# Two-layer trunk of gated linear attention, latent attention and mixture of experts

A Trainium2 kernel in Tile, and a series of changes to it. Each change is traced through the code, then its result is given.

Each of the two layers runs `mixer`, which combines gated linear attention with latent softmax attention, and then `moe`, which sends tokens to 16 experts with 64 places each. Weights arrive by DMA under named tags; `todo`, `atodo`, `free`, `blocked` and `held` decide at trace time which part goes into which tag, and most tags have one slot. `wunit` splits each block of 512 weight columns into a high and a low part for the matmuls, and calls `tick()`, which advances the generators in `aside`: `ada_steps`, which computes modulation vectors on GpSimd and VectorE, and `chain`, which normalises the linear attention output into `oah` and `oal`. Tokens beyond an expert's 64 places are handled by `overflow`, a conditional block that calls `spill`. Semaphores follow from the traced accesses, so a read is ordered after a write only if the code makes the write first, and a tile's slot passes on after its last access.

## The kernel

This version passes the check below. Parts that the changes do not touch are left out, as marked.

~~~python
from contextlib import ExitStack
import numpy as np
import concourse.bass as bass
import concourse.tile as tile
from concourse import mybir
from concourse._compat import with_exitstack
F32 = mybir.dt.float32
F32R = mybir.dt.float32r
U8 = mybir.dt.uint8
BF16 = mybir.dt.bfloat16
I32 = mybir.dt.int32
AF = mybir.ActivationFunctionType
ALU = mybir.AluOpType
AX = mybir.AxisListType
ENG = mybir.EngineType
P = 128
T = 256
NT = T // P
D = 1024
J = D // P
DEPTH = 2
EPS = 1e-6
HEADS = 4
LEVELS = (1, 2, 4, 8, 16, 32, 64)
MH = 8
NOPE = 64
ROPE = 32
DQK = NOPE + ROPE
MV = 64
QL = 384
KVL = 256
E = 16
NG = 4
CAP = 64
F = 512
FJ = F // P
IN_COLS = 4768
C_Q, C_F, C_V, C_HG, C_CQ, C_KV, C_KR, C_G = 0, 512, 1024, 1536, 2048, 2432, 2688, 2720
N_LAT = QL + KVL + ROPE
NW = 4
SEC = 8192
HALF = SEC // 2
QUART = SEC // 4
QD = D // 4
BIG = 1e30
MAGIC = 12582912.0
INV2PI = 0.15915494309189535
PI2_A, PI2_B, PI2_C = 6.28125, 0.0019350051879882812, 3.019916e-07
PI_F = 3.1415925
_VEC = [("ident", P), ("iota", CAP), ("mb", 64), ("swap", P), ("inv", 1), ("sgn", 1), ("four", 1), ("lt4", 16),
# ... lines 51 to 53 left out
_AT = {}
for _n, _w in _VEC:
    _AT[_n] = (sum(w for m, w in _VEC[:len(_AT)]), _w)
N_VEC = sum(w for _, w in _VEC)
N_MSK = P * (len(LEVELS) + 2)
SECTIONS = ("qf", "vg", "ga", "gb", "br", "out")
def _constants():
# ... lines 61 to 63 left out
    c["iota"] = np.tile(1 + np.arange(CAP), (P, 1))
# ... lines 65 to 72 left out
    c["lt4"] = np.tile((k[None, :] < k[:, None]).reshape(1, 16), (P, 1))
# ... lines 74 to 79 left out
def _rows(w, lead=0):
    *a, r, n = w.shape
    k = r // P
    w = w.reshape(*a, k, P, n)
    return np.moveaxis(w, -2, -3)
def _lay_out(v):
    parts, msk = _constants()
    def cols(a):
        a = a.reshape(-1, P)
        return a.T
# ... lines 90 to 98 left out
    def pick(*spans):
        return np.concatenate([w_in[..., a:b] for a, b in spans], axis=-1)
# ... lines 101 to 122 left out
def _ap(t, dims):
    return bass.AP(tensor=t.tensor, offset=t.offset, ap=[t.ap[0]] + [list(d) for d in dims])
@with_exitstack
def trunk(ctx: ExitStack, tc: tile.TileContext, x, pos, vec_in, msk_in, lat_in, wb, wq_in, wkv_in, ada_in, we,
# ... lines 127 to 129 left out
    one = ctx.enter_context(tc.tile_pool(name="one", bufs=1))
    wk = ctx.enter_context(tc.tile_pool(name="wk", bufs=1))
    ps = ctx.enter_context(tc.tile_pool(name="ps", bufs=8, space=bass.MemoryType.PSUM))
    uid = [0]
    def nm(s):
        uid[0] += 1
        return f"{s}_{uid[0]}"
    def bank():
        return ps.tile([P, 512], F32, tag="bank", name=nm("bank"))
    def t2(name, shape=None, dt=F32):
        return wk.tile(shape or [P, 2, T], dt, tag="t2", bufs=6, name=nm(name))
    def solo(tag, shape, dt=F32):
        return wk.tile(shape, dt, tag=tag, bufs=1, name=nm(tag))
    def mm(o, l, r, start, stop):
        pe.matmul(o, l, r, start=start, stop=stop)
# ... lines 145 to 149 left out
    def fetch(key, tag, src, at=0, cuts=1):
        assert tag in free, (key, tag)
        free.discard(tag)
        n = src.shape[-1]
        t = wk.tile([P, size[tag]], F32, tag=tag, bufs=1, name=nm("_".join(map(str, key)) + tag))
        o = t if len(src.shape) == 2 else t.rearrange("p (q n) -> p q n", n=n)
        for c in range(cuts):
            c = slice(c * n // cuts, (c + 1) * n // cuts)
            nc.sync.dma_start(o[..., c], src[..., c])
        held.setdefault(key, []).append((at, t, tag))
    vec = one.tile([P, N_VEC], F32, name="vec")
    nc.sync.dma_start(vec, vec_in)
    def v_(name, i=0, n=None):
        o, w = _AT[name]
        return vec[:, o + i:o + (i + n if n else w)]
    xT = one.tile([P, J, T], F32, name="xT")
    nc.sync.dma_start(xT, x)
    posi = solo("vm", [P, T], I32)
    nc.sync.dma_start(posi, bass.AP(tensor=pos.tensor, offset=pos.offset, ap=[[0, P], [1, T]]))
    msk = one.tile([P, len(LEVELS) + 1, P], U8, name="msk")
    ident, swap = v_("ident"), v_("swap")
    first = [(1, wk.tile([P, HALF], F32, tag="C0", bufs=1, name="sc1a"), 0),
             (1, wk.tile([P, HALF], F32, tag="C1", bufs=1, name="sc1b"), 2),
             (0, wk.tile([P, HALF], F32, tag="x0", bufs=1, name="sh1a"), 0),
             (0, wk.tile([P, HALF], F32, tag="x1", bufs=1, name="sh1b"), 2)]
    for i, t, q in first:
        cuts = 2 if (i, q) == (0, 2) else 1
        for c in range(cuts):
            o, n = t.rearrange("p (q n) -> p q n", q=2), 2 // cuts
            nc.sync.dma_start(o[:, c:c + n], ada_in[0, i, q + c:q + c + n].rearrange("q p n -> p q n"))
    ada_at = {0: [(0, 2), (0, 3), (0, 4), (0, 5), (1, 0), (1, 1)], 1: [(1, 2), (1, 3), (1, 4), (1, 5)]}
    todo, atodo, layer = [], [], [-1]
    for l in range(DEPTH):
        todo.append([("sec", l, n, h) for n in ("lat",) + SECTIONS for h in range(2)])
        todo.append([("moe", l, p, i, h) for p in range(E // 2) for i in range(3) for h in range(2)
                     if (p, i, h) != (0, 0, 1)])
    def issue():
        while todo and not todo[0]:
            todo.pop(0)
        for n, part in enumerate(todo[:2]):
            while part:
                key = part[0]
                if key[0] == "sec":
                    tags = ("A0", "A1", "B0") if key[2] in ("lat", "qf") else ("A0", "A1")
                elif key[1] > layer[0] or n and todo[0] and (todo[0][0][0] == "moe" or todo[0][0][2] in ("lat", "qf")):
                    break
                else:
                    tags = ("B0", "B1", "C0", "C1", "x0", "x1") + (() if n and todo[0] else ("A0", "A1"))
                s = [t for t in tags if t in free and t not in blocked]
                if not s:
                    break
                part.pop(0)
                if key[0] == "sec":
                    _, l, name, h = key
                    fetch(key, s[0], lat_in[l, h] if name == "lat" else wb[l, SECTIONS.index(name), h])
                else:
                    _, l, p, i, h = key
                    fetch(key[:4], s[0], we[l, p, i][:, h * HALF:(h + 1) * HALF], h * HALF,
                          cuts=2 if p == E // 2 - 1 else 1)
            if part and part[0][0] == "moe":
                break
        while atodo:
            key = atodo[0]
            tags = ("r0", "r1") if len(atodo) % 2 else ("B1",)
            if not free.issuperset(tags):
                break
            for n, t in enumerate(tags):
                src = ada_in[key[1], key[2], key[3] + n:key[3] + n + 2 // len(tags)].rearrange("q p n -> p q n")
                fetch(key, t, src, n)
            atodo.pop(0)
    def early(l):
        at = HALF
        for t in ("vm", "attn", "r1"):
            free.add(t)
            fetch(("moe", l, 0, 0), t, we[l, 0, 0][:, at:at + size[t]], at)
            at += size[t]
    def take(*key):
        return held[key][0][1]
    def done(*key):
        free.update(tag for _, _, tag in held.pop(key))
        issue()
    def spent(l, p, i, upto):
        keep = []
        for at, t, tag in held["moe", l, p, i]:
            if at + t.shape[1] <= upto:
                free.add(tag)
            else:
                keep.append((at, t, tag))
        held["moe", l, p, i] = keep
        issue()
    def own(*tags):
        for t in tags:
            assert t in free, t
            blocked.add(t)
    def disown(*tags):
        blocked.difference_update(tags)
        issue()
    def section(l, name):
        def cols(k, c):
            w = take("sec", l, name, c // 512).rearrange("p (k n) -> p k n", k=J)
            return w[:, k:k + 4, c % 512:c % 512 + P]
        return cols
    def expert(l, p, i, j, q, c0):
        n = F if i < 2 else D
        o = (2 * j + q) * n + c0
        at, t, _ = max((x for x in held["moe", l, p, i] if x[0] <= o), key=lambda x: x[0])
        return t[:, o - at:o - at + 512]
    ones = one.tile([P, P], F32, name="ones")
    gp.memset(ones, 1.0)
    epsb = one.tile([P, 1], F32, name="epsb")
    gp.memset(epsb, EPS)
    onesb = one.tile([P, P], BF16, name="onesb")
    gp.memset(onesb, 1.0)
    ca = one.tile([P, J], F32, name="ca")
    ac.activation(ca, v_("c"), AF.Silu)
    mod = [one.tile([P, 6, J], F32, name=f"mod{l}") for l in range(DEPTH)]
    def ada_sum(l, s, q, w, part):
        b = bank()
        for j in range(J):
            g = 32 * (j % 4)
            pe.matmul(b[g:g + 32, :QD], ca[:, j:j + 1].to_broadcast([P, 32]), w[:, j * QD:(j + 1) * QD],
                      start=j < 4, stop=j >= 4, tile_position=(0, g))
        ac.copy(part, b[:, :QD])
        return l, s, q, part, v_("four")
    def ada_finish(l, s, q, part, col):
        b = bank()
        for j in range(2):
            mm(b[:, j:j + 1], part[:, j * P:(j + 1) * P], col, True, True)
        ve.tensor_add(mod[l][:, s, 2 * q:2 * q + 2], b[:, :2], v_("adab", (l * 6 + s) * J + 2 * q, 2))
    def ada_steps(sections, cycle, wait):
        last = []
        for _ in range(wait):
            yield
        for l, s, q in ((*a, q) for a in sections for q in (0, 2)):
            we, wo = (t[:, i * QUART:(i + 1) * QUART] for _, t, g in held["ada", l, s, q]
                      for i in range(t.shape[1] // QUART))
            acc = wk.tile([P, 2, QD], F32, tag="acc", bufs=2, name=nm("acc"))
            wj = we.rearrange("p (j n) -> p j n", j=J)
            gp.tensor_tensor(wj, wj, ca.unsqueeze(2).to_broadcast([P, J, QD]), ALU.mult)
            for k in (4, 2, 1):
                k *= QD
                gp.tensor_tensor(we[:, :k] if k > QD else acc[:, 0], we[:, :k], we[:, k:2 * k], ALU.add)
            yield
            for j in range(J):
                wj, cj, a = wo[:, j * QD:(j + 1) * QD], ca[:, j:j + 1], acc[:, 1]
                if j:
                    op = ve.scalar_tensor_tensor(a, wj, cj, a, op0=ALU.mult, op1=ALU.add)
                else:
                    op = ve.tensor_scalar(a, wj, cj, None, op0=ALU.mult)
                tc.keep_in_program_order(op)
                if j % 2:
                    yield
            for a in last:
                ada_finish(*a)
            last = [(l, s, q + i, acc[:, i], ones[:, 0:1]) for i in range(2)]
            for _ in range(cycle - 5):
                yield
            done("ada", l, s, q)
        for a in last:
            ada_finish(*a)
    def warm(col, func=AF.Sqrt):
        w = wk.tile([P, 1], F32, tag="warm", bufs=2, name=nm("warm"))
        ac.activation(w, col, func, bias=epsb, scale=0.0)
    def square_sum(b, q):
        sq = t2("sq")
        ac.activation(sq, xT[:, 2 * q:2 * q + 2, :], AF.Square)
        for i in range(2):
            mm(b[:, :T], ones, sq[:, i, :], q + i == 0, q + i == 4)
    def rstd(b):
        r = t2("rstd", [P, T])
        ac.activation(r, b[:, :T], AF.Sqrt, bias=epsb, scale=1.0 / D)
        ve.reciprocal(r, r)
        return r
    def normed(b):
        r = rstd(b)
        hs = []
        for j in range(0, J, 2):
            hs.append(t2("h"))
            ve.tensor_mul(hs[-1], xT[:, j:j + 2, :], r.unsqueeze(1).to_broadcast([P, 2, T]))
        return hs
    def split(hi, lo, src, eng=ve):
        ac.copy(hi, src)
        eng.tensor_tensor(lo, src, hi, ALU.subtract)
    lb = one.tile([P, 2, HEADS], F32, name="lb")
    oml = one.tile([P, 2, HEADS], F32, name="oml")
    tri = one.tile([P, P], BF16, name="tri")
    cosT = one.tile([P, T], F32, name="cosT")
    sinT = one.tile([P, T], F32, name="sinT")
# ... lines 338 to 369 left out
    def masks():
        trif, mskf = t2("trif", [P, P]), solo("vm", [P, len(LEVELS) + 1, P])
        nc.sync.dma_start(trif, msk_in[:, N_MSK - P:])
        nc.sync.dma_start(mskf, msk_in[:, :N_MSK - P].rearrange("p (n t) -> p n t", t=P))
        gp.tensor_copy(tri, trif)
        gp.tensor_copy(msk, mskf)
    tables()
    b = bank()
    for q in range(4):
        square_sum(b, q)
    hs0 = normed(b)
    last = None
    for i, t, q in first:
        for c in range(2):
            part = wk.tile([P, QD], F32, tag="acc", bufs=2, name=nm("part"))
            part = ada_sum(0, i, q + c, t[:, c * QUART:(c + 1) * QUART], part)
            if last:
                ada_finish(*last)
            last = part
    ada_finish(*last)
    def mixer(l, hs, after):
        own("B1", "C0", "C1", "x0", "x1")
        layer[0] = l
        issue()
        wq, wqr = solo("o9", [P, 3, MH * NOPE]), solo("attn", [P, 3, MH * ROPE])
        n = 3 * MH * NOPE
        nc.sync.dma_start(wq, wq_in[l, :, :n].rearrange("p (k n) -> p k n", k=3))
        nc.sync.dma_start(wqr, wq_in[l, :, n:].rearrange("p (k n) -> p k n", k=3))
        HG, GQ = (wk.tile([P, HALF], F32, tag=t, bufs=1, name=nm(t)) for t in ("C0", "C1"))
        fT, qs, hg, vh = (HG[:, i * 1024:(i + 1) * 1024].rearrange("p (h t) -> p h t", h=HEADS) for i in range(4))
        vhv = HG[:, 3072:4096].rearrange("p (t n) -> p t n", t=NT)
        ga = GQ[:, 0:2048].rearrange("p (j t) -> p j t", j=J)
        wkv = GQ[:, 0:2048].rearrange("p (k n) -> p k n", k=2)
        QK = GQ[:, 2048:4096].rearrange("p (a h t) -> p a h t", a=2, h=HEADS)
        nc.sync.dma_start(wkv, wkv_in[l].rearrange("p (k n) -> p k n", k=2))
        sh1, sc1, g1 = (mod[l][:, s, :] for s in (0, 1, 2))
        hh = solo("hA", [P, J, T], F32R)
        hl = solo("hB", [P, J, T], F32R)
        a = wk.tile([P, J], F32, tag="acol", bufs=2, name=nm("acol"))
        ve.scalar_tensor_tensor(a, sc1, 1.0, v_("n1g", l * J, J), op0=ALU.add, op1=ALU.mult)
        for j, h in zip(range(0, J, 2), hs):
            for i in range(2):
                k = j + i
                ac.activation(hh[:, k, :], h[:, i, :], AF.Identity, bias=sh1[:, k:k + 1], scale=a[:, k:k + 1])
                ve.tensor_scalar(h[:, i, :], h[:, i, :], a[:, k:k + 1], sh1[:, k:k + 1], op0=ALU.mult, op1=ALU.add)
            ve.tensor_tensor(hl[:, j:j + 2, :], h, hh[:, j:j + 2, :], ALU.subtract)
        aside = []
        def tick():
            for g in list(aside):
                if next(g, aside) is aside:
                    aside.remove(g)
        W = solo("x1", [P, NW, 2, 4, P], F32R)
        unit = [0]
        def wunit(src):
            u = unit[0] % NW
            unit[0] += 1
            v = [W[:, u, i] for i in range(2)]
            if src.shape[1] < 4:
                v = [a.rearrange("p k n -> p (k n)").rearrange("p (k n) -> p k n", k=2) for a in v]
            if len(src.shape) == 4:
                split(*(a.rearrange("p k (d n) -> p k d n", d=4) for a in v), src)
            else:
                split(*v, src)
            tick()
            return v
        def product(w, x, k0, o, first, last):
            wh, wl = w
            for k in range(4):
                for q, (a, b) in enumerate(((wh, x[0]), (wh, x[1]), (wl, x[0]))):
                    pe.matmul(o, a[:, k, :], b[:, k0 + k, :], start=first and k == 0 and q == 0,
                              stop=last and k == 3 and q == 2)
        def dense(w, c0, x, o, ks=(0, 4), kx=0):
            for n, k in enumerate(ks):
                product(wunit(w(k, c0)), x, k - kx, o, n == 0, n == len(ks) - 1)
        def pair(w, c0, x, **kw):
            b = bank()
            for i in range(2):
                dense(w, c0 + i * P, x, b[:, i * T:(i + 1) * T], **kw)
            return b
        def gemm(lhs, rhs, n, o):
            for k in range(n):
                mm(o, lhs(k), rhs(k), k == 0, k == n - 1)
        hx = (hh, hl)
        k0 = QL + KVL
        cq = HG[:, 3072:3840].rearrange("p (b t) -> p b t", b=3)
# ... lines 455 to 457 left out
        for k in (0, 4):
            w = take("sec", l, "lat", k // 4)[:, :4 * N_LAT].rearrange("p (k n) -> p k n", k=4)
            for i in range(6):
                if i < 5:
                    src = w[:, :, i * P:(i + 1) * P]
                else:
                    src = w[:, :, k0:k0 + ROPE].unsqueeze(2).to_broadcast([P, 4, 4, ROPE])
                product(wunit(src), hx, k, bs[i][:, :T], k == 0, k == 4)
            done("sec", l, "lat", k // 4)
            if k == 0:
                atodo.extend(("ada", *a, q) for a in ada_at[l] for q in (0, 2))
                issue()
        if l == 0:
            masks()
        aside.append(ada_steps(ada_at[l], *((7, 8) if l == 0 else (9, 4))))
        for i in range(5):
            ac.copy(lat[i], bs[i][:, :T])
        kr = t2("kr")
        ac.copy(kr[:, 0, :], bs[5][:, :T])
        b = bank()
        mm(b[:, :T], swap, kr[:, 0, :], True, True)
        rows = slice(64, 96)
        ve.tensor_mul(kr[rows, 1, :], kr[rows, 0, :], cosT[rows])
        ve.tensor_mul(kr[rows, 0, :], b[rows, :T], sinT[rows])
        ve.tensor_add(kr[rows, 0, :], kr[rows, 0, :], kr[rows, 1, :])
        qkT = solo("x0", [P, 2, MH, T])
        qT, kT = qkT[:, 0], qkT[:, 1]
        ac.copy(kT[rows], kr[rows, 0, :].unsqueeze(1).to_broadcast([32, MH, T]))
        w = section(l, "qf")
        for i in range(2):
# ... lines 488 to 494 left out
        for i in range(5):
            if i in (0, 2, 3):
                sq = t2("lsq")
                n = 1 if i == 2 else 2
                ac.activation(sq[:, :n, :], ckv if i == 3 else cq[:, i:i + n, :], AF.Square)
            mm(b[:, :T] if i < 3 else b[:, T:], ones, sq[:, i % 2 if i < 3 else i - 3, :],
# ... lines 501 to 513 left out
        ve.tensor_scalar(QK[:, 1], fT, -1.0, 1.0, op0=ALU.mult, op1=ALU.add)
        ve.tensor_scalar(qs, qs, P ** -0.5, None, op0=ALU.mult)
        ve.tensor_mul(QK[:, 0], qs, fT)
        rb_, sb_ = bank(), bank()
        for i in range(2):
            gemm(lambda k: wqr[:, k, i * P:(i + 1) * P], lambda k: lat[k], 3, rb_[:, i * T:(i + 1) * T])
        qr = t2("qr")
        ac.copy(qr, rb_)
        mm(sb_, swap, qr, True, True)
        ra, rbt = t2("ra"), t2("rbt")
        ve.tensor_mul(ra, qr, cosT.unsqueeze(1).to_broadcast([P, 2, T]))
        ve.tensor_mul(rbt, sb_.rearrange("p (i t) -> p i t", i=2),
                      sinT.unsqueeze(1).to_broadcast([P, 2, T]))
        for i in range(4):
            q4 = slice(32 * i, 32 * i + 32)
            gp.tensor_tensor(qT[64:96, i::4, :], ra[q4], rbt[q4], ALU.add)
        def up(wt, xs, dst):
            for i in range(2):
                b = bank()
                for h in range(2):
                    n = 2 * i + h
                    gemm(lambda k: wt[:, k, n * P:(n + 1) * P], lambda k: xs[k], len(xs), b[:, h * T:(h + 1) * T])
                for q in range(2):
                    ac.copy(dst[0:64, 4 * i + q:4 * i + q + 3:2, :],
                            b[64 * q:64 * q + 64, :].rearrange("p (h t) -> p h t", h=2))
        tick()
        up(wq, lat[:3], qT)
        tick()
        up(wkv, lat[3:], kT)
        tick()
        vmv = solo("vm", [P, NT, 512])
        for t in range(NT):
            b = bank()
            gemm(lambda k: lat[3 + k][:, t * P:(t + 1) * P], lambda k: wkv[:, k, 512:], 2, b)
            ac.copy(vmv[:, t, :], b)
        attn = solo("attn", [P, NT, HEADS, P])
        ve.memset(attn, 0.0)
        tot = [HG[:, 0:1024]]
        for n in range(6):
            tot.append(HG[:, 2048 - (1024 >> n):2048 - (1024 >> (n + 1))])
        def level_products(n):
            src = [QK[:, 0], QK[:, 1]] if n >= 0 else [qs, QK[:, 1]]
            for t in range(NT):
                b = bank()
                for h in range(HEADS):
                    mm(b[:, h * P:(h + 1) * P], src[1][:, h, t * P:(t + 1) * P],
                       src[0][:, h, t * P:(t + 1) * P], True, True)
                ve.copy_predicated(attn[:, t], msk[:, n + 1, :].unsqueeze(1).to_broadcast([P, HEADS, P]),
                                   b.rearrange("p (h t) -> p h t", h=HEADS))
        def level_update(n):
            m = LEVELS[n]
            nb = HEADS * T // (2 * m)
            v = _ap(QK[:, 0], [[HEADS * T - m, 2], [2 * m, nb], [1, m]])
            v = bass.AP(tensor=v.tensor, offset=v.offset + m, ap=v.ap)
            f = _ap(tot[n], [[1, 2], [2, nb], [0, m]])
            ve.tensor_mul(v, v, f)
            if n < 6:
                ve.tensor_mul(tot[n + 1], tot[n][:, 0::2], tot[n][:, 1::2])
        ob = solo("o9", [P, 2, 4, T], F32R)
        scale = DQK ** -0.5
        def scores(t, hs):
            nk = (t + 1) * P
            b = bank()
            bv = b.rearrange("p (h k) -> p h k", k=nk)
            for i, h in enumerate(hs):
                mm(bv[:, i, :], qT[:96, h, t * P:(t + 1) * P], kT[:96, h, :nk], True, False)
                mm(bv[:, i, nk - 64:], ident, v_("mb"), False, True)
            n = len(hs)
            mx = wk.tile([P, 4], F32, tag="mx", bufs=2, name=nm("mx"))
            sm = wk.tile([P, 4], F32, tag="sm", bufs=2, name=nm("sm"))
            ve.tensor_reduce(mx[:, :n], bv, axis=AX.X, op=ALU.max)
            ve.tensor_scalar(mx[:, :n], mx[:, :n], -scale, None, op0=ALU.mult)
            p = t2("p", [P, n, nk])
            for i in range(n):
                ac.activation(p[:, i, :], bv[:, i, :], AF.Exp, bias=mx[:, i:i + 1], scale=scale,
                              accum_out=sm[:, i:i + 1])
            ve.reciprocal(sm[:, :n], sm[:, :n])
            ve.tensor_mul(p, p, sm[:, :n].unsqueeze(2).to_broadcast([P, n, nk]))
            return p
        def attend(t, hs, p):
            nk = t + 1
            b = bank()
            for i in range(len(hs)):
                for k in range(nk):
                    pe.transpose(b[:, (i * nk + k) * P:(i * nk + k + 1) * P],
                                 p[:, i, k * P:(k + 1) * P], ident)
            pt = t2("pt", [P, len(hs), nk, P])
            ac.copy(pt, b)
            yield
            b = bank()
            for i0 in range(0, len(hs), 2):
                for k in range(nk):
                    for q in range(2):
                        h = hs[i0 + q]
                        pe.matmul(b[64 * q:64 * q + 64, i0 * 64:i0 * 64 + P],
                                  vmv[:, k, h * MV:(h + 1) * MV], pt[:, i0 + q, k, :],
                                  start=(k == 0), stop=(k == nk - 1), tile_position=(0, 64 * q))
            n = len(hs) // 2
            hp = slice(hs[0] // 2, hs[0] // 2 + n)
            bv = b[:, :n * P].rearrange("p (i q) -> p i q", i=n)
            split(ob[:, 0, hp, t * P:(t + 1) * P], ob[:, 1, hp, t * P:(t + 1) * P], bv)
        def gate(w, g, i):
            b = pair(w, 256 * i, hx)
            ac.activation(g[:, 2 * i:2 * i + 2, :], b, AF.Tanh, scale=0.5)
        def fill():
# ... lines 619 to 627 left out
            for r in range(2):
                for n in range(4):
                    wh, wl = wunit(w[:, 2 * n:2 * n + 2, r * T:(r + 1) * T])
                    for t in range(NT):
                        for k in range(2):
                            for q, (x, a) in enumerate(((hh, wh), (hh, wl), (hl, wh))):
                                pe.matmul(bt[t][:, r * T:(r + 1) * T], x[:, 2 * n + k, t * P:(t + 1) * P],
                                          a[:, k, :], start=(n == 0 and k == 0 and q == 0),
# ... lines 636 to 638 left out
            done("sec", l, "vg", 1)
            yield
            w = section(l, "ga")
            for i in range(4):
                gate(w, ga, i)
                if i % 2:
                    done("sec", l, "ga", i // 2)
                yield
        filler = fill()
        units = [(0, (0, 1, 2, 3)), (0, (4, 5, 6, 7))] + [(1, (2 * i, 2 * i + 1)) for i in range(4)]
        pend = None
        level_products(-1)
        next(filler)
        for n in range(7):
            level_products(n)
            level_update(n)
            tick()
            if n < 6:
                p = scores(*units[n])
            if pend is not None:
                a = attend(*pend)
                next(a)
            next(filler, None)
            tick()
            if pend is not None:
                next(a, None)
            pend = (*units[n], p) if n < 6 else None
        b = bank()
        for h in range(HEADS):
            mm(b[:, h * P:(h + 1) * P], QK[:, 1, h, 0:P], QK[:, 0, h, P:T], True, True)
        cross = t2("cross", [P, HEADS, P])
        ve.tensor_copy(cross, b.rearrange("p (h t) -> p h t", h=HEADS))
        ob_ = [bank(), bank()]
        for h in range(HEADS):
            b, q = ob_[h // 2], h % 2
            hs = slice(h * P, (h + 1) * P)
            mm(b[:, q * T:q * T + P], vhv[:, 0, hs], attn[:, 0, h, :], True, True)
            mm(b[:, q * T + P:(q + 1) * T], vhv[:, 0, hs], cross[:, h, :], True, False)
            mm(b[:, q * T + P:(q + 1) * T], vhv[:, 1, hs], attn[:, 1, h, :], False, True)
        oah, oal = solo("attn", [P, 4, T], F32R), solo("vm", [P, 4, T], F32R)
        disown("x0")
        gb = GQ[:, 2048:4096].rearrange("p (j t) -> p j t", j=J)
        w = section(l, "gb")
        sqs = []
        for b in ob_:
            sqs.append(t2("osq"))
            ac.activation(sqs[-1], b, AF.Square)
        gate(w, gb, 0)
        rs = []
        for sq in sqs:
            b2 = bank()
            for q in range(2):
                mm(b2[:, q * T:(q + 1) * T], ones, sq[:, q, :], True, True)
            rs.append(t2("or"))
            ac.activation(rs[-1], b2, AF.Sqrt, bias=epsb, scale=1.0 / P)
        def chain():
            yield
            for i, b in enumerate(ob_):
                r, o = rs[i], t2("o")
                for q in range(2):
                    h = 2 * i + q
                    for t in range(NT):
                        ve.reciprocal(r[:, q, t * P:(t + 1) * P], r[:, q, t * P:(t + 1) * P])
                        yield
                    ve.scalar_tensor_tensor(o[:, q, :], b[:, q * T:(q + 1) * T], v_("hgn", 4 * l + h, 1),
                                            r[:, q, :], op0=ALU.mult, op1=ALU.mult)
                    yield
                gp.tensor_tensor(o, o, hg[:, 2 * i:2 * i + 2, :], ALU.mult)
                yield
                split(oah[:, 2 * i:2 * i + 2, :], oal[:, 2 * i:2 * i + 2, :], o, gp)
                yield
        aside.append(chain())
        gate(w, gb, 1)
        done("sec", l, "gb", 0)
        gate(w, gb, 2)
        gate(w, gb, 3)
        done("sec", l, "gb", 1)
        while len(aside) > 1 or aside and l:
            tick()
        disown("C0")
        mg = [solo(t, [P, J, T], F32R) for t in ("hA", "hB")]
        w = section(l, "br")
        for i in range(4):
            js = slice(2 * i, 2 * i + 2)
            for g, ks, o in ((gb, 4, (ob[:, 0], ob[:, 1])), (ga, 0, (oah, oal))):
                b = pair(w, 256 * i, o, ks=(ks,), kx=ks)
                ve.scalar_tensor_tensor(g[:, js, :], g[:, js, :], 1.0, b.rearrange("p (h t) -> p h t", h=2),
                                        op0=ALU.add, op1=ALU.mult)
            m = t2("m")
            eng = gp if i < 3 else ve
            eng.tensor_tensor(m, gb[:, js, :], ga[:, js, :], ALU.add)
            split(mg[0][:, js, :], mg[1][:, js, :], m, eng)
            if i % 2:
                done("sec", l, "br", i // 2)
        disown("C1")
        while aside:
            tick()
        disown("B1")
        early(l)
        hg1 = wk.tile([P, J], F32, tag="hg1", bufs=1, name=nm("hg1"))
        ve.tensor_scalar(hg1, g1, 0.5, None, op0=ALU.mult)
        w = section(l, "out")
        warm(gb[:, J - 1, 0:1])
        next(after)
        for i in range(4):
            b = pair(w, 256 * i, mg)
            for h in range(2):
                j = 2 * i + h
                ve.scalar_tensor_tensor(xT[:, j, :], b[:, h * T:(h + 1) * T], hg1[:, j:j + 1],
                                        xT[:, j, :], op0=ALU.mult, op1=ALU.add)
            if i % 2:
                done("sec", l, "out", i // 2)
# ... lines 751 to 753 left out
    def moe(l):
        sh2, sc2, g2 = (mod[l][:, s, :] for s in (3, 4, 5))
        acol = wk.tile([P, J], F32, tag="acol", bufs=2, name=nm("acol"))
        ve.scalar_tensor_tensor(acol, sc2, 1.0, v_("n2g", l * J, J), op0=ALU.add, op1=ALU.mult)
        small = wk.tile([P, 512], F32, tag="acc", bufs=2, name=nm("small"))
        used = [0]
        def sm(shape, name, dt=F32):
            if dt != F32:
                return wk.tile(shape, dt, tag=name, bufs=1, name=nm(name))
            n = int(np.prod(shape[1:]))
            v = small[:, used[0]:used[0] + n]
            used[0] += n
            return v.rearrange("p (a b) -> p a b", b=shape[2]) if len(shape) == 3 else v
# ... lines 767 to 798 left out
        TE = [P, NT, E]
        TG = [P, NT, NG]
# ... lines 801 to 815 left out
        def ahead(v, n, o):
            sh = [P, n, 4, 4]
            vi, vj = v.unsqueeze(3).to_broadcast(sh), v.unsqueeze(2).to_broadcast(sh)
            gt, eq = (cmp[:, i, :16 * n].rearrange("p (n i j) -> p n i j", n=n, i=4) for i in range(2))
            ve.tensor_tensor(eq, vj, vi, ALU.is_equal)
            ve.tensor_tensor(gt, vj, vi, ALU.is_gt)
            ve.tensor_tensor(eq, eq, lt4.unsqueeze(1).to_broadcast(sh), ALU.mult)
            ve.tensor_add(gt, gt, eq)
            ve.tensor_reduce(o, gt, axis=AX.X, op=ALU.add)
# ... lines 825 to 862 left out
        sr = wk.tile([P, 512], F32R, tag="acc", bufs=2, name=nm("sr"))
# ... lines 864 to 871 left out
        def build_scatter(i):
            for t in range(NT):
                b = bank()
                for q in range(4):
                    mm(b[:, q * P:(q + 1) * P], oh[t][:, 4 * i + q, :], identr, True, True)
                ac.copy(St[i][:, :, t * P:(t + 1) * P], b.rearrange("p (q t) -> p q t", q=4))
        def weights(p):
            b = bank()
            for n in range(4):
                mm(b[:, :2], oh[n // 2][:, p, :], cws[:, n % 2, n // 2, 2 * p:2 * p + 2], n == 0, n == 3)
            for q in range(2):
                h = slice(64 * q, 64 * q + 64)
                ve.tensor_copy(wcol[h, p:p + 1], b[h, q:q + 1])
# ... lines 885 to 898 left out
        def pair_mm(x, i, p, halves=1):
            bs = [bank() for _ in range(halves)]
            k = FJ if i == 2 else J
            for j in range(k):
                for half, b in enumerate(bs):
                    for q in range(2):
                        pe.matmul(b[64 * q:64 * q + 64, :], x(j, q), expert(l, p, i, j, q, half * 512),
                                  start=(j == 0), stop=(j == k - 1), tile_position=(0, 64 * q))
                spent(l, p, i, (j + 1) * SEC // k)
            return bs
        def scatter(p, total=None):
            for i in range(4):
                b = bank()
                for q in range(2):
                    j = 2 * i + q
                    for n in range(2):
                        mm(b[:, q * T:(q + 1) * T], yv[:, n, j * P:(j + 1) * P], St[p // 4][:, p % 4, :],
                           n == 0, n == 1)
                for q in range(2):
                    j = 2 * i + q
                    ve.scalar_tensor_tensor(xT[:, j, :], b[:, q * T:(q + 1) * T], g2[:, j:j + 1],
                                            xT[:, j, :], op0=ALU.mult, op1=ALU.add)
                if total is not None:
                    square_sum(total, i)
        def overflow():
            over = nc.values_load(cmaxi[0:1, 0:1], engines=[ENG.SP, ENG.Activation, ENG.DVE, ENG.PE, ENG.Pool],
                                  min_val=0, max_val=T)
            room = [t for t in ("C0", "C1", "x0", "x1", "B1") if t in free][:2]
            with tc.If(over > CAP):
                both = solo(room[0], [P, 2, J * T])
                hT = both[:, 0].rearrange("p (j t) -> p j t", j=J)
                htok = both[:, 1].rearrange("p (t j d) -> p t j d", t=NT, j=J)
                ve.tensor_add(htok, hth, htl)
                for t in range(NT):
                    for i in range(2):
                        b = bank()
                        for q in range(4):
                            pe.transpose(b[:, q * P:(q + 1) * P], htok[:, t, 4 * i + q, :], ident)
                        for q in range(4):
                            j = 4 * i + q
                            ve.tensor_scalar(hT[:, j, t * P:(t + 1) * P], b[:, q * P:(q + 1) * P],
                                             acol[:, j:j + 1], sh2[:, j:j + 1], op0=ALU.mult, op1=ALU.add)
                with tc.For_i(0, E // 2, 1) as p:
                    for q in range(2):
                        spill(l, p, q, hT, left[:, :, q::2], g2, room[1])
        gather(0)
        for p in range(E // 2):
            xs = lambda j, q: xe[:, j, p % 2, 64 * q:64 * q + 64]
            bg, = pair_mm(xs, 0, p)
            he = t2("he", [P, FJ, P])
            sg = t2("sg", [P, FJ, P])
            ac.activation(sg, bg.rearrange("s (j f) -> s j f", j=FJ), AF.Silu)
            bu, = pair_mm(xs, 1, p)
# ... lines 952 to 958 left out
            for j in range(FJ):
                pe.transpose(b[:, j * P:(j + 1) * P], he[:, j, :], ident)
            heT = t2("heT", [P, FJ, P])
            ac.copy(heT, b.rearrange("p (j s) -> p j s", j=FJ))
            if p:
                scatter(p - 1)
            if p == E // 2 - 1:
                overflow()
                warm(xT[:, 0, 0:1])
            wc = wcol[:, p:p + 1]
            for half, b in enumerate(pair_mm(lambda j, q: heT[:, j, 64 * q:64 * q + 64], 2, p, 2)):
                c = slice(half * 512, (half + 1) * 512)
                ac.activation(yv[:, 0, c], b, AF.Copy, scale=wc)
                ve.scalar_tensor_tensor(yv[:, 1, c], b, wc, yv[:, 0, c], op0=ALU.mult, op1=ALU.subtract)
        sums.append(bank())
        scatter(E // 2 - 1, sums[-1])
    def spill(l, p, q, hT, lefts, g2, room):
        w = solo(room, [P, HALF])
        gu = w[:, :2 * J * P].rearrange("p (i j f) -> p i j f", i=2, j=J)
        wd = w[:, 2048:3072]
        ldiag = w[:, 3072:3328].rearrange("p (t d) -> p t d", t=NT)
        lrow, hh = w[:, 3328:3584], w[:, 3584:3840]
        lcol = w[:, 3840:3840 + NT].unsqueeze(2)
        ve.tensor_copy(lcol, lefts[:, :, bass.ds(p, 1)])
        for t in range(NT):
            ve.tensor_scalar(ldiag[:, t, :], ident, lcol[:, t, :], None, op0=ALU.mult)
        b = bank()
        for t in range(NT):
            mm(b[:, t * P:(t + 1) * P], ones, ldiag[:, t, :], True, True)
        ve.tensor_copy(lrow, b[:, :T])
        for fb in range(FJ):
            for i in range(2):
                nc.sync.dma_start(gu[:, i], we[l, bass.ds(p, 1), i].rearrange(
                    "o p (j q f) -> p (o j) q f", j=J, q=2)[:, :, q, fb * P:(fb + 1) * P])
            c0 = (2 * fb + q) * D
            nc.sync.dma_start(wd, we[l, bass.ds(p, 1), 2, :, c0:c0 + D].rearrange("o p d -> p (o d)"))
            b = bank()
            for i in range(2):
                for j in range(J):
                    mm(b[:, i * T:(i + 1) * T], gu[:, i, j, :], hT[:, j, :], j == 0, j == J - 1)
            ac.activation(hh, b[:, :T], AF.Silu)
            ve.tensor_mul(hh, hh, b[:, T:])
            ve.tensor_mul(hh, hh, lrow)
            for j in range(0, J, 2):
                b = bank()
                for i in range(2):
                    mm(b[:, i * T:(i + 1) * T], wd[:, (j + i) * P:(j + i + 1) * P], hh, True, True)
                for i in range(2):
                    ve.scalar_tensor_tensor(xT[:, j + i, :], b[:, i * T:(i + 1) * T], g2[:, j + i:j + i + 1],
                                            xT[:, j + i, :], op0=ALU.mult, op1=ALU.add)
    def final():
        o = solo("hA", [P, J, T])
        r = rstd(sums[-1])
        for j in range(0, J, 2):
            for i in (j, j + 1):
                ve.scalar_tensor_tensor(o[:, i, :], xT[:, i, :], v_("fg", i, 1), r, op0=ALU.mult, op1=ALU.mult)
            if j % 4 == 2:
                nc.sync.dma_start(out[:, j - 2:j + 2, :], o[:, j - 2:j + 2, :])
    sums = []
    if stop == "pre":
        nc.sync.dma_start(out, xT)
        return
    for l in range(DEPTH):
        m = moe(l)
        mixer(l, normed(sums[-1]) if l else hs0, m)
        if stop == f"mix{l}":
            nc.sync.dma_start(out, xT)
            return
        for _ in m:
            pass
        if stop == f"moe{l}":
            nc.sync.dma_start(out, xT)
            return
    final()
def kernel(**inputs):
# ... lines 1034 to 1037 left out
    for name, a in _lay_out(inputs).items():
        arrays[f"in_{name}"] = a
        args.append(nc.dram_tensor(f"in_{name}", a.shape, mybir.dt.from_np(a.dtype), kind="ExternalInput").ap())
    out = nc.dram_tensor("out_x", (P, J, T), F32, kind="ExternalOutput").ap()
# ... lines 1042 to 1047 left out
~~~

## The check

Each version is built for the chip and then run in the instruction-level simulator with its race detector on. The run must end, and the outputs must be finite and agree with the reference within bounds. A version can fail by a data race (a PSUM bank conflict among them), a semaphore race, a deadlock, NaN or inf, wrong values, a read of memory that it has not written, or a refusal by the build. The simulator fills memory that was never written with NaN and refuses most reads of bytes that still belong to an earlier tile. Tile gives a tile its slot at its first write; tiles of one tag take their slots in the order in which the code first writes them, while other ready work may be reordered; a deadlock over slots is found when the kernel is built.

## Change 1, to the kernel above

~~~diff
--- before.py
+++ after.py
@@ -182,7 +182,7 @@
     for l in range(DEPTH):
         todo.append([("sec", l, n, h) for n in ("lat",) + SECTIONS for h in range(2)])
         todo.append([("moe", l, p, i, h) for p in range(E // 2) for i in range(3) for h in range(2)
-                     if (p, i, h) != (0, 0, 1)])
+                     if (p, i, h) != (0, 0, 0)])
     def issue():
         while todo and not todo[0]:
             todo.pop(0)
@@ -218,7 +218,7 @@
                 fetch(key, t, src, n)
             atodo.pop(0)
     def early(l):
-        at = HALF
+        at = 0
         for t in ("vm", "attn", "r1"):
             free.add(t)
             fetch(("moe", l, 0, 0), t, we[l, 0, 0][:, at:at + size[t]], at)
@@ -276,10 +276,8 @@
         for j in range(2):
             mm(b[:, j:j + 1], part[:, j * P:(j + 1) * P], col, True, True)
         ve.tensor_add(mod[l][:, s, 2 * q:2 * q + 2], b[:, :2], v_("adab", (l * 6 + s) * J + 2 * q, 2))
-    def ada_steps(sections, cycle, wait):
+    def ada_steps(sections, cycle):
         last = []
-        for _ in range(wait):
-            yield
         for l, s, q in ((*a, q) for a in sections for q in (0, 2)):
             we, wo = (t[:, i * QUART:(i + 1) * QUART] for _, t, g in held["ada", l, s, q]
                       for i in range(t.shape[1] // QUART))
@@ -293,10 +291,9 @@
             for j in range(J):
                 wj, cj, a = wo[:, j * QD:(j + 1) * QD], ca[:, j:j + 1], acc[:, 1]
                 if j:
-                    op = ve.scalar_tensor_tensor(a, wj, cj, a, op0=ALU.mult, op1=ALU.add)
+                    ve.scalar_tensor_tensor(a, wj, cj, a, op0=ALU.mult, op1=ALU.add)
                 else:
-                    op = ve.tensor_scalar(a, wj, cj, None, op0=ALU.mult)
-                tc.keep_in_program_order(op)
+                    ve.tensor_scalar(a, wj, cj, None, op0=ALU.mult)
                 if j % 2:
                     yield
             for a in last:
@@ -390,6 +387,7 @@
     def mixer(l, hs, after):
         own("B1", "C0", "C1", "x0", "x1")
         layer[0] = l
+        atodo.extend(("ada", *a, q) for a in ada_at[l] for q in (0, 2))
         issue()
         wq, wqr = solo("o9", [P, 3, MH * NOPE]), solo("attn", [P, 3, MH * ROPE])
         n = 3 * MH * NOPE
@@ -413,7 +411,7 @@
                 ac.activation(hh[:, k, :], h[:, i, :], AF.Identity, bias=sh1[:, k:k + 1], scale=a[:, k:k + 1])
                 ve.tensor_scalar(h[:, i, :], h[:, i, :], a[:, k:k + 1], sh1[:, k:k + 1], op0=ALU.mult, op1=ALU.add)
             ve.tensor_tensor(hl[:, j:j + 2, :], h, hh[:, j:j + 2, :], ALU.subtract)
-        aside = []
+        aside = [ada_steps(ada_at[l], 7 if l == 0 else 11)]
         def tick():
             for g in list(aside):
                 if next(g, aside) is aside:
@@ -464,12 +462,8 @@
                     src = w[:, :, k0:k0 + ROPE].unsqueeze(2).to_broadcast([P, 4, 4, ROPE])
                 product(wunit(src), hx, k, bs[i][:, :T], k == 0, k == 4)
             done("sec", l, "lat", k // 4)
-            if k == 0:
-                atodo.extend(("ada", *a, q) for a in ada_at[l] for q in (0, 2))
-                issue()
         if l == 0:
             masks()
-        aside.append(ada_steps(ada_at[l], *((7, 8) if l == 0 else (9, 4))))
         for i in range(5):
             ac.copy(lat[i], bs[i][:, :T])
         kr = t2("kr")
@@ -536,11 +530,8 @@
                 for q in range(2):
                     ac.copy(dst[0:64, 4 * i + q:4 * i + q + 3:2, :],
                             b[64 * q:64 * q + 64, :].rearrange("p (h t) -> p h t", h=2))
-        tick()
         up(wq, lat[:3], qT)
-        tick()
         up(wkv, lat[3:], kT)
-        tick()
         vmv = solo("vm", [P, NT, 512])
         for t in range(NT):
             b = bank()
@@ -652,14 +643,12 @@
         for n in range(7):
             level_products(n)
             level_update(n)
-            tick()
             if n < 6:
                 p = scores(*units[n])
             if pend is not None:
                 a = attend(*pend)
                 next(a)
             next(filler, None)
-            tick()
             if pend is not None:
                 next(a, None)
             pend = (*units[n], p) if n < 6 else None
@@ -703,9 +692,9 @@
                     ve.scalar_tensor_tensor(o[:, q, :], b[:, q * T:(q + 1) * T], v_("hgn", 4 * l + h, 1),
                                             r[:, q, :], op0=ALU.mult, op1=ALU.mult)
                     yield
-                gp.tensor_tensor(o, o, hg[:, 2 * i:2 * i + 2, :], ALU.mult)
+                ve.tensor_mul(o, o, hg[:, 2 * i:2 * i + 2, :])
                 yield
-                split(oah[:, 2 * i:2 * i + 2, :], oal[:, 2 * i:2 * i + 2, :], o, gp)
+                split(oah[:, 2 * i:2 * i + 2, :], oal[:, 2 * i:2 * i + 2, :], o)
                 yield
         aside.append(chain())
         gate(w, gb, 1)
@@ -725,9 +714,8 @@
                 ve.scalar_tensor_tensor(g[:, js, :], g[:, js, :], 1.0, b.rearrange("p (h t) -> p h t", h=2),
                                         op0=ALU.add, op1=ALU.mult)
             m = t2("m")
-            eng = gp if i < 3 else ve
-            eng.tensor_tensor(m, gb[:, js, :], ga[:, js, :], ALU.add)
-            split(mg[0][:, js, :], mg[1][:, js, :], m, eng)
+            ve.tensor_add(m, gb[:, js, :], ga[:, js, :])
+            split(mg[0][:, js, :], mg[1][:, js, :], m)
             if i % 2:
                 done("sec", l, "br", i // 2)
         disown("C1")
@@ -985,17 +973,22 @@
         b = bank()
         for t in range(NT):
             mm(b[:, t * P:(t + 1) * P], ones, ldiag[:, t, :], True, True)
+        lrow = t2("lrow", [P, T])
         ve.tensor_copy(lrow, b[:, :T])
         for fb in range(FJ):
+            w = solo(room, [P, HALF])
+            gu = w[:, :2 * J * P].rearrange("p (i j f) -> p i j f", i=2, j=J)
             for i in range(2):
                 nc.sync.dma_start(gu[:, i], we[l, bass.ds(p, 1), i].rearrange(
                     "o p (j q f) -> p (o j) q f", j=J, q=2)[:, :, q, fb * P:(fb + 1) * P])
+            wd = w[:, 2 * J * P:2 * J * P + D]
             c0 = (2 * fb + q) * D
             nc.sync.dma_start(wd, we[l, bass.ds(p, 1), 2, :, c0:c0 + D].rearrange("o p d -> p (o d)"))
             b = bank()
             for i in range(2):
                 for j in range(J):
                     mm(b[:, i * T:(i + 1) * T], gu[:, i, j, :], hT[:, j, :], j == 0, j == J - 1)
+            hh = t2("hh", [P, T])
             ac.activation(hh, b[:, :T], AF.Silu)
             ve.tensor_mul(hh, hh, b[:, T:])
             ve.tensor_mul(hh, hh, lrow)
~~~

This change fetches the first expert half in `early`, starts `ada_steps` with the mixer, drops explicit ticks, moves GpSimd work to VectorE, and has `spill` retake `w` per `fb`, with `lrow` and `hh` from `t2`. Two things are to be checked: whether layer 0's `chain` has written `oah` and `oal` before `br` reads them, and whether no access to the first `w` follows its replacement's first write.

Before `aside.append(chain())` layer 0 ticks 64 times: 12 for `lat`, 16 each for `qf`, `vg` and `ga` (8192 columns, 512 a unit), 4 in `gate(w, gb, 0)`. `chain` makes its last `split` on its 17th call and leaves on its 18th, tick 82; `ada_steps` yields 12 × 7 = 84 times and leaves on tick 85. So the `while` loop ends on `chain`, and `br` finds `oah` and `oal` whole. Of the first `w` only `lcol` and `ldiag` are accessed, ahead of the `fb` loop; `gu`, `wd`, `lrow` and `hh` are rebound, so nothing follows the replacement's first write.

Tag `t2` has six slots. Under `with tc.If(over > CAP):` the two `spill` calls write one `lrow` and four `hh` each: ten tiles, all six slots. The block is scheduled as one unit and needs them free at its start. `heT`, written before `overflow()`, is read after it by `pair_mm`, which leaves five. Those matmuls first write `bank` tiles that come after the block's own, so they wait for the block; the block waits for `heT`'s slot; `heT` waits for the matmuls.

Verdict: it deadlocks.

Result: the version deadlocked.

~~~text
DeadlockException: Deadlock detected!
Tile ada_1_2_2r0_540_4418 (needed by I-4419, InstDMACopy from kernel.py::158) is waiting for a slot of tag 'r0' of pool 'wk' (bufs=1); all of that tag's slots are held by r0_280_2776.
Tile lrow_460_3961 (needed by I-3903, BassTileConditionalBlock from kernel.py::915) is waiting for a slot of tag 't2' of pool 'wk' (bufs=6); only 1 of that tag's slots is held (by heT_448_3859), but this control-flow block can't start until as many are free as its body uses.
Tile sec_1_lat_1A1_523_4344 (needed by I-4345, InstDMACopy from kernel.py::158) is waiting for a slot of tag 'A1' of pool 'wk' (bufs=1); all of that tag's slots are held by moe_0_7_2A1_430_3728.
[cut]
~~~

## Change 2, to the kernel above

~~~diff
--- before.py
+++ after.py
@@ -182,7 +182,7 @@
     for l in range(DEPTH):
         todo.append([("sec", l, n, h) for n in ("lat",) + SECTIONS for h in range(2)])
         todo.append([("moe", l, p, i, h) for p in range(E // 2) for i in range(3) for h in range(2)
-                     if (p, i, h) != (0, 0, 1)])
+                     if (p, i, h) != (0, 0, 0)])
     def issue():
         while todo and not todo[0]:
             todo.pop(0)
@@ -218,7 +218,7 @@
                 fetch(key, t, src, n)
             atodo.pop(0)
     def early(l):
-        at = HALF
+        at = 0
         for t in ("vm", "attn", "r1"):
             free.add(t)
             fetch(("moe", l, 0, 0), t, we[l, 0, 0][:, at:at + size[t]], at)
@@ -276,10 +276,8 @@
         for j in range(2):
             mm(b[:, j:j + 1], part[:, j * P:(j + 1) * P], col, True, True)
         ve.tensor_add(mod[l][:, s, 2 * q:2 * q + 2], b[:, :2], v_("adab", (l * 6 + s) * J + 2 * q, 2))
-    def ada_steps(sections, cycle, wait):
+    def ada_steps(sections, cycle):
         last = []
-        for _ in range(wait):
-            yield
         for l, s, q in ((*a, q) for a in sections for q in (0, 2)):
             we, wo = (t[:, i * QUART:(i + 1) * QUART] for _, t, g in held["ada", l, s, q]
                       for i in range(t.shape[1] // QUART))
@@ -293,10 +291,9 @@
             for j in range(J):
                 wj, cj, a = wo[:, j * QD:(j + 1) * QD], ca[:, j:j + 1], acc[:, 1]
                 if j:
-                    op = ve.scalar_tensor_tensor(a, wj, cj, a, op0=ALU.mult, op1=ALU.add)
+                    ve.scalar_tensor_tensor(a, wj, cj, a, op0=ALU.mult, op1=ALU.add)
                 else:
-                    op = ve.tensor_scalar(a, wj, cj, None, op0=ALU.mult)
-                tc.keep_in_program_order(op)
+                    ve.tensor_scalar(a, wj, cj, None, op0=ALU.mult)
                 if j % 2:
                     yield
             for a in last:
@@ -390,6 +387,7 @@
     def mixer(l, hs, after):
         own("B1", "C0", "C1", "x0", "x1")
         layer[0] = l
+        atodo.extend(("ada", *a, q) for a in ada_at[l] for q in (0, 2))
         issue()
         wq, wqr = solo("o9", [P, 3, MH * NOPE]), solo("attn", [P, 3, MH * ROPE])
         n = 3 * MH * NOPE
@@ -413,7 +411,7 @@
                 ac.activation(hh[:, k, :], h[:, i, :], AF.Identity, bias=sh1[:, k:k + 1], scale=a[:, k:k + 1])
                 ve.tensor_scalar(h[:, i, :], h[:, i, :], a[:, k:k + 1], sh1[:, k:k + 1], op0=ALU.mult, op1=ALU.add)
             ve.tensor_tensor(hl[:, j:j + 2, :], h, hh[:, j:j + 2, :], ALU.subtract)
-        aside = []
+        aside = [ada_steps(ada_at[l], 7 if l == 0 else 11)]
         def tick():
             for g in list(aside):
                 if next(g, aside) is aside:
@@ -464,12 +462,8 @@
                     src = w[:, :, k0:k0 + ROPE].unsqueeze(2).to_broadcast([P, 4, 4, ROPE])
                 product(wunit(src), hx, k, bs[i][:, :T], k == 0, k == 4)
             done("sec", l, "lat", k // 4)
-            if k == 0:
-                atodo.extend(("ada", *a, q) for a in ada_at[l] for q in (0, 2))
-                issue()
         if l == 0:
             masks()
-        aside.append(ada_steps(ada_at[l], *((7, 8) if l == 0 else (9, 4))))
         for i in range(5):
             ac.copy(lat[i], bs[i][:, :T])
         kr = t2("kr")
@@ -536,11 +530,8 @@
                 for q in range(2):
                     ac.copy(dst[0:64, 4 * i + q:4 * i + q + 3:2, :],
                             b[64 * q:64 * q + 64, :].rearrange("p (h t) -> p h t", h=2))
-        tick()
         up(wq, lat[:3], qT)
-        tick()
         up(wkv, lat[3:], kT)
-        tick()
         vmv = solo("vm", [P, NT, 512])
         for t in range(NT):
             b = bank()
@@ -703,9 +694,9 @@
                     ve.scalar_tensor_tensor(o[:, q, :], b[:, q * T:(q + 1) * T], v_("hgn", 4 * l + h, 1),
                                             r[:, q, :], op0=ALU.mult, op1=ALU.mult)
                     yield
-                gp.tensor_tensor(o, o, hg[:, 2 * i:2 * i + 2, :], ALU.mult)
+                ve.tensor_mul(o, o, hg[:, 2 * i:2 * i + 2, :])
                 yield
-                split(oah[:, 2 * i:2 * i + 2, :], oal[:, 2 * i:2 * i + 2, :], o, gp)
+                split(oah[:, 2 * i:2 * i + 2, :], oal[:, 2 * i:2 * i + 2, :], o)
                 yield
         aside.append(chain())
         gate(w, gb, 1)
@@ -725,9 +716,8 @@
                 ve.scalar_tensor_tensor(g[:, js, :], g[:, js, :], 1.0, b.rearrange("p (h t) -> p h t", h=2),
                                         op0=ALU.add, op1=ALU.mult)
             m = t2("m")
-            eng = gp if i < 3 else ve
-            eng.tensor_tensor(m, gb[:, js, :], ga[:, js, :], ALU.add)
-            split(mg[0][:, js, :], mg[1][:, js, :], m, eng)
+            ve.tensor_add(m, gb[:, js, :], ga[:, js, :])
+            split(mg[0][:, js, :], mg[1][:, js, :], m)
             if i % 2:
                 done("sec", l, "br", i // 2)
         disown("C1")
~~~

This change fetches the first expert half in `early`, starts `ada_steps` at the mixer's beginning without a wait, drops the ticks around `up` but keeps those in the level loop, and moves GpSimd work to VectorE. Two things are to be checked: whether `early` and `issue` together load each part of expert 0 once, and whether layer 0's `chain` has written all of `oah` and `oal` before `br` reads them.

`early` now starts at 0 and fills `vm`, `attn` and `r1`; the same three sizes fill `HALF` to `SEC` in the kernel above, so here they cover columns 0 to 4095. `todo` leaves out only `(0, 0, 0)`, so `issue` loads columns 4096 to 8191. Each part is loaded once.

Layer 0's `ada_steps` yields 12 × 7 = 84 times and leaves on tick 85. Ticks before `aside.append(chain())` are 12 for `lat`, 16 each for `qf`, `vg` and `ga` (8192 columns, 512 a unit), 14 in the level loop and 4 in `gate(w, gb, 0)`: 78. The other three gates tick 12 times, so `ada_steps` leaves on the seventh. `while len(aside) > 1 or aside and l:` then finds one entry with `l` = 0 and never ticks; `chain` has had 12 calls.

In `br` the `gb` pair ticks twice and the `ga` pair's first unit once: 15 calls. `chain` writes blocks 0 and 1 of `oah` on call 9, blocks 2 and 3 on call 17. `product` reads `b[:, k0 + k, :]` for all four, so block 2 is read while its bytes still belong to the earlier `attn` tile.

Verdict: it reads memory that it has not written, or goes out of bounds.

Result: the version read memory that it had not written, or went out of bounds.

~~~text
RuntimeError: Attempt to read data for sbuf tensor attn_209_1872 (id: 132) accessed memory that's potentially conflicting with
  - attn_103_928 (line 142, id: 83)
~~~

## Change 3, to the kernel above

~~~diff
--- before.py
+++ after.py
@@ -182,7 +182,7 @@
     for l in range(DEPTH):
         todo.append([("sec", l, n, h) for n in ("lat",) + SECTIONS for h in range(2)])
         todo.append([("moe", l, p, i, h) for p in range(E // 2) for i in range(3) for h in range(2)
-                     if (p, i, h) != (0, 0, 1)])
+                     if (p, i, h) != (0, 0, 0)])
     def issue():
         while todo and not todo[0]:
             todo.pop(0)
@@ -218,7 +218,7 @@
                 fetch(key, t, src, n)
             atodo.pop(0)
     def early(l):
-        at = HALF
+        at = 0
         for t in ("vm", "attn", "r1"):
             free.add(t)
             fetch(("moe", l, 0, 0), t, we[l, 0, 0][:, at:at + size[t]], at)
@@ -276,10 +276,8 @@
         for j in range(2):
             mm(b[:, j:j + 1], part[:, j * P:(j + 1) * P], col, True, True)
         ve.tensor_add(mod[l][:, s, 2 * q:2 * q + 2], b[:, :2], v_("adab", (l * 6 + s) * J + 2 * q, 2))
-    def ada_steps(sections, cycle, wait):
+    def ada_steps(sections, cycle):
         last = []
-        for _ in range(wait):
-            yield
         for l, s, q in ((*a, q) for a in sections for q in (0, 2)):
             we, wo = (t[:, i * QUART:(i + 1) * QUART] for _, t, g in held["ada", l, s, q]
                       for i in range(t.shape[1] // QUART))
@@ -293,10 +291,9 @@
             for j in range(J):
                 wj, cj, a = wo[:, j * QD:(j + 1) * QD], ca[:, j:j + 1], acc[:, 1]
                 if j:
-                    op = ve.scalar_tensor_tensor(a, wj, cj, a, op0=ALU.mult, op1=ALU.add)
+                    ve.scalar_tensor_tensor(a, wj, cj, a, op0=ALU.mult, op1=ALU.add)
                 else:
-                    op = ve.tensor_scalar(a, wj, cj, None, op0=ALU.mult)
-                tc.keep_in_program_order(op)
+                    ve.tensor_scalar(a, wj, cj, None, op0=ALU.mult)
                 if j % 2:
                     yield
             for a in last:
@@ -390,6 +387,7 @@
     def mixer(l, hs, after):
         own("B1", "C0", "C1", "x0", "x1")
         layer[0] = l
+        atodo.extend(("ada", *a, q) for a in ada_at[l] for q in (0, 2))
         issue()
         wq, wqr = solo("o9", [P, 3, MH * NOPE]), solo("attn", [P, 3, MH * ROPE])
         n = 3 * MH * NOPE
@@ -413,7 +411,7 @@
                 ac.activation(hh[:, k, :], h[:, i, :], AF.Identity, bias=sh1[:, k:k + 1], scale=a[:, k:k + 1])
                 ve.tensor_scalar(h[:, i, :], h[:, i, :], a[:, k:k + 1], sh1[:, k:k + 1], op0=ALU.mult, op1=ALU.add)
             ve.tensor_tensor(hl[:, j:j + 2, :], h, hh[:, j:j + 2, :], ALU.subtract)
-        aside = []
+        aside = [ada_steps(ada_at[l], 7 if l == 0 else 11)]
         def tick():
             for g in list(aside):
                 if next(g, aside) is aside:
@@ -464,12 +462,8 @@
                     src = w[:, :, k0:k0 + ROPE].unsqueeze(2).to_broadcast([P, 4, 4, ROPE])
                 product(wunit(src), hx, k, bs[i][:, :T], k == 0, k == 4)
             done("sec", l, "lat", k // 4)
-            if k == 0:
-                atodo.extend(("ada", *a, q) for a in ada_at[l] for q in (0, 2))
-                issue()
         if l == 0:
             masks()
-        aside.append(ada_steps(ada_at[l], *((7, 8) if l == 0 else (9, 4))))
         for i in range(5):
             ac.copy(lat[i], bs[i][:, :T])
         kr = t2("kr")
@@ -536,11 +530,8 @@
                 for q in range(2):
                     ac.copy(dst[0:64, 4 * i + q:4 * i + q + 3:2, :],
                             b[64 * q:64 * q + 64, :].rearrange("p (h t) -> p h t", h=2))
-        tick()
         up(wq, lat[:3], qT)
-        tick()
         up(wkv, lat[3:], kT)
-        tick()
         vmv = solo("vm", [P, NT, 512])
         for t in range(NT):
             b = bank()
@@ -652,14 +643,12 @@
         for n in range(7):
             level_products(n)
             level_update(n)
-            tick()
             if n < 6:
                 p = scores(*units[n])
             if pend is not None:
                 a = attend(*pend)
                 next(a)
             next(filler, None)
-            tick()
             if pend is not None:
                 next(a, None)
             pend = (*units[n], p) if n < 6 else None
@@ -703,9 +692,9 @@
                     ve.scalar_tensor_tensor(o[:, q, :], b[:, q * T:(q + 1) * T], v_("hgn", 4 * l + h, 1),
                                             r[:, q, :], op0=ALU.mult, op1=ALU.mult)
                     yield
-                gp.tensor_tensor(o, o, hg[:, 2 * i:2 * i + 2, :], ALU.mult)
+                ve.tensor_mul(o, o, hg[:, 2 * i:2 * i + 2, :])
                 yield
-                split(oah[:, 2 * i:2 * i + 2, :], oal[:, 2 * i:2 * i + 2, :], o, gp)
+                split(oah[:, 2 * i:2 * i + 2, :], oal[:, 2 * i:2 * i + 2, :], o)
                 yield
         aside.append(chain())
         gate(w, gb, 1)
@@ -725,9 +714,8 @@
                 ve.scalar_tensor_tensor(g[:, js, :], g[:, js, :], 1.0, b.rearrange("p (h t) -> p h t", h=2),
                                         op0=ALU.add, op1=ALU.mult)
             m = t2("m")
-            eng = gp if i < 3 else ve
-            eng.tensor_tensor(m, gb[:, js, :], ga[:, js, :], ALU.add)
-            split(mg[0][:, js, :], mg[1][:, js, :], m, eng)
+            ve.tensor_add(m, gb[:, js, :], ga[:, js, :])
+            split(mg[0][:, js, :], mg[1][:, js, :], m)
             if i % 2:
                 done("sec", l, "br", i // 2)
         disown("C1")
@@ -985,8 +973,11 @@
         b = bank()
         for t in range(NT):
             mm(b[:, t * P:(t + 1) * P], ones, ldiag[:, t, :], True, True)
+        lrow = t2("lrow", [P, T])
         ve.tensor_copy(lrow, b[:, :T])
         for fb in range(FJ):
+            w = solo(room, [P, HALF])
+            gu = w[:, :2 * J * P].rearrange("p (i j f) -> p i j f", i=2, j=J)
             for i in range(2):
                 nc.sync.dma_start(gu[:, i], we[l, bass.ds(p, 1), i].rearrange(
                     "o p (j q f) -> p (o j) q f", j=J, q=2)[:, :, q, fb * P:(fb + 1) * P])
~~~

This change fetches the first expert half in `early`, starts `ada_steps` earlier with fewer ticks, moves GpSimd work to VectorE, and in `spill` takes `lrow` from `t2` and a new `w` and `gu` per `fb`. Two things are to be checked: whether every view used in the `fb` loop, `wd` and `hh` included, belongs to a tile still holding its slot, and whether layer 0's `chain` ends before `br` reads `oah`.

`gu`, `wd`, `ldiag`, `hh` and `lcol` start as views of the first `w` in `spill`. Inside the `fb` loop the diff rebinds only `w` and `gu`, to a new tile of tag `room`; `wd` and `hh` remain columns 2048 to 3071 and 3584 to 3839 of the first `w`. `solo` gives that tag `bufs=1`.

At `fb` = 0 the DMA into `gu[:, i]` is the new tile's first write and needs the one slot. The first `w` gives it up after its last access, and `ac.activation(hh, b[:, :T], AF.Silu)` and the matmuls over `wd` and `hh` are still to come. That `b` is the product of the new `gu` with `hT`. The DMA waits for the slot, the slot for `hh`'s readers, `hh` for `b`, and `b` for the DMA.

The other place holds: 64 ticks precede `aside.append(chain())`, `chain` leaves on its 18th call, tick 82, and `ada_steps`, with 12 × 7 = 84 yields, on tick 85, so the `while` loop completes `oah`. The circle inside `spill` remains.

Verdict: it deadlocks.

Result: the version deadlocked.

~~~text
DeadlockException: Deadlock detected!
Tile C1_461_3963 (needed by I-3964, InstDMACopy from kernel.py::982) is waiting for a slot of tag 'C1' of pool 'wk' (bufs=1); all of that tag's slots are held by C1_458_3954.
If the tiles on a line above must be live at the same time, raise bufs= for their tag or give some of them another tag.
  line 1033, in kernel: with tile.TileContext(nc) as tc:
~~~

## Change 4, to the kernel above

~~~diff
--- before.py
+++ after.py
@@ -182,7 +182,7 @@
     for l in range(DEPTH):
         todo.append([("sec", l, n, h) for n in ("lat",) + SECTIONS for h in range(2)])
         todo.append([("moe", l, p, i, h) for p in range(E // 2) for i in range(3) for h in range(2)
-                     if (p, i, h) != (0, 0, 1)])
+                     if (p, i, h) != (0, 0, 0)])
     def issue():
         while todo and not todo[0]:
             todo.pop(0)
@@ -218,7 +218,7 @@
                 fetch(key, t, src, n)
             atodo.pop(0)
     def early(l):
-        at = HALF
+        at = 0
         for t in ("vm", "attn", "r1"):
             free.add(t)
             fetch(("moe", l, 0, 0), t, we[l, 0, 0][:, at:at + size[t]], at)
@@ -276,10 +276,8 @@
         for j in range(2):
             mm(b[:, j:j + 1], part[:, j * P:(j + 1) * P], col, True, True)
         ve.tensor_add(mod[l][:, s, 2 * q:2 * q + 2], b[:, :2], v_("adab", (l * 6 + s) * J + 2 * q, 2))
-    def ada_steps(sections, cycle, wait):
+    def ada_steps(sections, cycle):
         last = []
-        for _ in range(wait):
-            yield
         for l, s, q in ((*a, q) for a in sections for q in (0, 2)):
             we, wo = (t[:, i * QUART:(i + 1) * QUART] for _, t, g in held["ada", l, s, q]
                       for i in range(t.shape[1] // QUART))
@@ -293,10 +291,9 @@
             for j in range(J):
                 wj, cj, a = wo[:, j * QD:(j + 1) * QD], ca[:, j:j + 1], acc[:, 1]
                 if j:
-                    op = ve.scalar_tensor_tensor(a, wj, cj, a, op0=ALU.mult, op1=ALU.add)
+                    ve.scalar_tensor_tensor(a, wj, cj, a, op0=ALU.mult, op1=ALU.add)
                 else:
-                    op = ve.tensor_scalar(a, wj, cj, None, op0=ALU.mult)
-                tc.keep_in_program_order(op)
+                    ve.tensor_scalar(a, wj, cj, None, op0=ALU.mult)
                 if j % 2:
                     yield
             for a in last:
@@ -390,6 +387,7 @@
     def mixer(l, hs, after):
         own("B1", "C0", "C1", "x0", "x1")
         layer[0] = l
+        atodo.extend(("ada", *a, q) for a in ada_at[l] for q in (0, 2))
         issue()
         wq, wqr = solo("o9", [P, 3, MH * NOPE]), solo("attn", [P, 3, MH * ROPE])
         n = 3 * MH * NOPE
@@ -413,7 +411,7 @@
                 ac.activation(hh[:, k, :], h[:, i, :], AF.Identity, bias=sh1[:, k:k + 1], scale=a[:, k:k + 1])
                 ve.tensor_scalar(h[:, i, :], h[:, i, :], a[:, k:k + 1], sh1[:, k:k + 1], op0=ALU.mult, op1=ALU.add)
             ve.tensor_tensor(hl[:, j:j + 2, :], h, hh[:, j:j + 2, :], ALU.subtract)
-        aside = []
+        aside = [ada_steps(ada_at[l], 7 if l == 0 else 11)]
         def tick():
             for g in list(aside):
                 if next(g, aside) is aside:
@@ -464,12 +462,8 @@
                     src = w[:, :, k0:k0 + ROPE].unsqueeze(2).to_broadcast([P, 4, 4, ROPE])
                 product(wunit(src), hx, k, bs[i][:, :T], k == 0, k == 4)
             done("sec", l, "lat", k // 4)
-            if k == 0:
-                atodo.extend(("ada", *a, q) for a in ada_at[l] for q in (0, 2))
-                issue()
         if l == 0:
             masks()
-        aside.append(ada_steps(ada_at[l], *((7, 8) if l == 0 else (9, 4))))
         for i in range(5):
             ac.copy(lat[i], bs[i][:, :T])
         kr = t2("kr")
@@ -536,11 +530,8 @@
                 for q in range(2):
                     ac.copy(dst[0:64, 4 * i + q:4 * i + q + 3:2, :],
                             b[64 * q:64 * q + 64, :].rearrange("p (h t) -> p h t", h=2))
-        tick()
         up(wq, lat[:3], qT)
-        tick()
         up(wkv, lat[3:], kT)
-        tick()
         vmv = solo("vm", [P, NT, 512])
         for t in range(NT):
             b = bank()
@@ -652,14 +643,12 @@
         for n in range(7):
             level_products(n)
             level_update(n)
-            tick()
             if n < 6:
                 p = scores(*units[n])
             if pend is not None:
                 a = attend(*pend)
                 next(a)
             next(filler, None)
-            tick()
             if pend is not None:
                 next(a, None)
             pend = (*units[n], p) if n < 6 else None
@@ -703,9 +692,9 @@
                     ve.scalar_tensor_tensor(o[:, q, :], b[:, q * T:(q + 1) * T], v_("hgn", 4 * l + h, 1),
                                             r[:, q, :], op0=ALU.mult, op1=ALU.mult)
                     yield
-                gp.tensor_tensor(o, o, hg[:, 2 * i:2 * i + 2, :], ALU.mult)
+                ve.tensor_mul(o, o, hg[:, 2 * i:2 * i + 2, :])
                 yield
-                split(oah[:, 2 * i:2 * i + 2, :], oal[:, 2 * i:2 * i + 2, :], o, gp)
+                split(oah[:, 2 * i:2 * i + 2, :], oal[:, 2 * i:2 * i + 2, :], o)
                 yield
         aside.append(chain())
         gate(w, gb, 1)
@@ -725,9 +714,8 @@
                 ve.scalar_tensor_tensor(g[:, js, :], g[:, js, :], 1.0, b.rearrange("p (h t) -> p h t", h=2),
                                         op0=ALU.add, op1=ALU.mult)
             m = t2("m")
-            eng = gp if i < 3 else ve
-            eng.tensor_tensor(m, gb[:, js, :], ga[:, js, :], ALU.add)
-            split(mg[0][:, js, :], mg[1][:, js, :], m, eng)
+            ve.tensor_add(m, gb[:, js, :], ga[:, js, :])
+            split(mg[0][:, js, :], mg[1][:, js, :], m)
             if i % 2:
                 done("sec", l, "br", i // 2)
         disown("C1")
~~~

This change fetches the first expert half in `early`, queues the `ada` fetches and starts `ada_steps` at the mixer's beginning, drops explicit ticks around `up` and in the level loop, and moves GpSimd work to VectorE. Two things are to be checked: whether `held` has each `ada` key when `ada_steps` reaches it, and whether layer 0's `chain` has written `oah` and `oal` before `br` reads them.

`atodo` receives 12 keys in layer 0 (8 in layer 1, also even) ahead of the mixer's first `issue()`. With `len(atodo)` 12 the first goes to `B1`, with 11 the second to `r0` and `r1`; with 10 `B1` is no longer in `free` and the loop stops. That loop tests `free` and not `blocked`, and `own` has just asserted `B1` in `free`. Between here and the old place, sections go only to `A0`, `A1` and `B0`, so `r0` and `r1` are as free as they were there. Each `done("ada", l, s, q)` frees one set of tags, and its `issue()` fetches the key two places on into it. So `held` has every key when `ada_steps` reaches it.

Ticks before `aside.append(chain())` in layer 0 are 12 for `lat`, 16 each for `qf`, `vg` and `ga` (8192 columns, 512 a unit) and 4 in `gate(w, gb, 0)`: 64. Three more gates bring 76. `chain` makes its last `split` on its 17th call, tick 81, and leaves on tick 82. `ada_steps` yields 12 × 7 = 84 times and leaves on tick 85. `while len(aside) > 1 or aside and l:` therefore ends on `chain` in layer 0, and in layer 1 it ticks until `aside` is empty, so `oah` and `oal` are fully written before `br` reads them. `early` loads columns 0 to 4095 of `we[l, 0, 0]`, and `issue`, whose list leaves out only `(0, 0, 0)`, loads the rest.

Verdict: it passes the check.

Result: the version passed the check.
